# A change to a kernel

A Trainium2 kernel in raw Bass. Each change is traced through the code before it is run; then its result is given, and at the end why.

## The inputs

From the reference program:

~~~python
D_MODEL = 1024
BATCH = 1
SEQ = 128
DEPTH = 1
DEC_BATCH = 1
DEC_SEQ = 512
PAST_LEN = 128
GRID_W = 64
D_MIX = D_MODEL
D_RWKV = D_MIX // 2
D_HYENA = D_MIX - D_RWKV
RWKV_HEAD = 64
RWKV_HEADS = D_RWKV // RWKV_HEAD
DECAY_LORA = 64
ICLR_LORA = 64
GATE_LORA = 128
HYENA_ORDER = 2
FILTER_BANDS = 8
FILTER_EMB = 1 + 2 * FILTER_BANDS
FILTER_HIDDEN = 64
DECAY_TARGET = 1e-2
FAST_DECAY_PCT = 0.3
SLOW_DECAY_PCT = 1.5
N_KEYS = 128
N_EXPERTS = N_KEYS * N_KEYS
PEER_HEADS = 8
PEER_TOPK = 16
PEER_DKEY = 256
PEER_HALF = PEER_DKEY // 2
PEER_CHUNK = 128
D_IN = 3 * D_RWKV + 3 * D_HYENA
EPS = 1e-6
GN_EPS = 64e-5
kernel_name = 'hymba_rwkv7_hyena_peer_diffusion_step'
~~~

The reference program's inputs, by name, type and shape:

~~~text
x_prompt: float32 [1, 128, 1024]
x_sample: float32 [1, 512, 1024]
state_rwkv: float32 [1, 1, 2, 8, 64, 64]
c: float32 [1, 1024]
c_ctx: float32 [1024]
w_ada: float32 [1, 1024, 6144]
b_ada: float32 [1, 6144]
norm_mix: float32 [1, 1024]
norm_ffn: float32 [1, 1024]
w_in: float32 [1, 1024, 3072]
conv_w: float32 [1, 3, 3072]
w_out: float32 [1, 1024, 1024]
rwkv_w0: float32 [1, 2, 512]
rwkv_w1: float32 [1, 2, 1024, 64]
rwkv_w2: float32 [1, 2, 64, 512]
rwkv_a0: float32 [1, 2, 512]
rwkv_a1: float32 [1, 2, 1024, 64]
rwkv_a2: float32 [1, 2, 64, 512]
rwkv_g1: float32 [1, 1024, 128]
rwkv_g2: float32 [1, 128, 512]
rwkv_k_k: float32 [1, 512]
rwkv_k_a: float32 [1, 512]
rwkv_r_k: float32 [1, 2, 8, 64]
rwkv_ln_w: float32 [1, 512]
rwkv_ln_b: float32 [1, 512]
hy_f_w1: float32 [1, 17, 64]
hy_f_b1: float32 [1, 64]
hy_f_w2: float32 [1, 64, 64]
hy_f_b2: float32 [1, 64]
hy_freq: float32 [1, 2, 64]
hy_f_w3: float32 [1, 64, 2048]
hy_bias: float32 [1, 2, 512]
hy_norm: float32 [1, 512]
peer_wq: float32 [1, 1024, 2048]
peer_keys: float32 [1, 2, 8, 128, 128]
peer_u: float32 [1, 16384, 1024]
peer_v: float32 [1, 16384, 1024]
final_norm: float32 [1024]
~~~

## The kernel

This version passes the check below. Parts that the changes do not touch are left out, as marked.

~~~python
import math
from contextlib import ExitStack
import numpy as np
import concourse.bass as bass
from concourse import mybir
F32 = mybir.dt.float32
U32 = mybir.dt.uint32
ALU = mybir.AluOpType
ACT = mybir.ActivationFunctionType
AX = mybir.AxisListType
P = 128
D = 1024
KD = D // P
LC, LL = 128, 512
T = LC + LL
NT = T // P
NLT = LL // P
# ... lines 18 to 25 left out
EXPH, TOPK, NKEY = 8, 16, 128
# ... lines 27 to 31 left out
SB = 53200
# ... lines 33 to 36 left out
        self.eng, self.chain, self.count, self.last, self.offset, self.passed = eng, chain, {}, None, 0, None
    def do(self, ins, sem=None):
        sem = sem or self.chain
        ins.then_inc(sem, 1)
        self.count[id(sem)] = self.count.get(id(sem), 0) + 1
        self.last = (sem, self.count[id(sem)])
    def settle(self):
        if isinstance(self.offset, int):
            self.eng.wait_ge(self.last[0], self.last[1] + self.offset)
        else:
            self.eng.wait_ge(self.last[0], self.last[1] + self.offset)
            self.eng.sem_inc(self.passed, 1)
RING = 8
# ... lines 50 to 58 stand in the diff
def context_slots():
    slots, last, uses, out = 2 * CR, {}, {}, []
    for n in range(2 * SLOTS):
        k = n % CR if n < WIDE_FROM else (n - WIDE_FROM) % slots if n < WIDE_TO else (n - WIDE_TO) % CR
        out.append((k, last.get(k), uses.get(k, 0) + 1))
        last[k], uses[k] = n, uses.get(k, 0) + 1
    return out, [uses[k] for k in range(CR, slots)]
# ... lines 66 to 77 stand in the diff
ROUND = 1.5 * 2.0 ** 23
TWO_PI = (6.28125, 2 * math.pi - 6.28125)
PI_IN = 3.1415925
PREP_PE = (1, 3, 7, 8, 9, 10, 11)
PREP_ACT = {1: 1, 2: 1, 4: 1, 5: 2, 7: 1, 8: 1, 9: 1, 10: 1, 11: 1}
PREP_DVE = {2: 2, 3: 2, 4: 3, 5: 2, 6: 1}
def weight_chunks():
    order = [("ada", j) for j in range(4)]
# ... lines 86 to 88 left out
def program(nc, a, outs):
# ... lines 90 to 93 left out
    with ExitStack() as ctx:
        def sem(name):
            return ctx.enter_context(nc.semaphore(name))
        arena = ctx.enter_context(nc.sbuf_tensor("arena", [P, SB], F32))
        ps = ctx.enter_context(nc.psum_tensor("ps", [P, 8, 512], F32))
        def at(off, *shape):
            n = int(np.prod(shape))
            v = arena[:, off:off + n]
            if len(shape) == 2:
                v = v.rearrange("p (a b) -> p a b", b=shape[1])
            elif len(shape) == 3:
                v = v.rearrange("p (a b c) -> p a b c", b=shape[1], c=shape[2])
            elif len(shape) == 4:
                v = v.rearrange("p (a b c d) -> p a b c d", b=shape[1], c=shape[2], d=shape[3])
            return v
# ... lines 109 to 118 left out
        x = keep(NT, D)
# ... lines 120 to 129 left out
        rw = Region(w_end, SB)
# ... lines 131 to 142 left out
        sc = Region(rw.at_, SB)
# ... lines 144 to 147 left out
        wsg, av, pi_, pinv, pex = (sc(DR) for _ in range(5))
        kd2, bt2 = ([sc(DR), two(DR)] for _ in range(2))
# ... lines 150 to 166 left out
        hx = Region(x.offset, x.offset + NT * D)
# ... lines 168 to 179 left out
        wc = [at(x.offset, KD, 512), at(hT_at + D, KD, 512), at(hv.offset + 3 * DR, KD, 512)]
        wq_in, wq_turn = (2, 1, 0, 2), (2, 2, 2, 3)
        xc = at(x.offset + 4 * D, D)
        g2_c = rkv[:, 0, 0, :]
        cs_ = Region(rw.at_, sc_end)
        keyT_c = cs_(2 * EXPH, NKEY)
        keyN_c = cs_(2 * EXPH, NKEY)
        scx = at(keyN_c.offset, 2 * EXPH, NKEY)
        mixT = cs_(KD, P)
        hT_c = cs_(KD, P)
        gbc_c = cs_(D)
        omul_c = cs_(DR)
        qbuf_c = cs_(2, P)
        h2_c = at(hv.offset + DR, D)
# ... lines 194 to 197 left out
        rt = Region(hT_at + D, hT_at + KD * T)
        ts_c, tp_c, ti_c, tj_c = (rt(EXPH, TOPK) for _ in range(4))
# ... lines 200 to 204 left out
        gring_c = [at(x.offset + i * D, D) for i in range(CR)] + [at(w_end + i * D, D) for i in range(CR)]
        acc_c = [at(x.offset + 4 * D, D), at(hT_at + 4 * D, D)]
        junk_c = [v.bitcast(mybir.dt.bfloat16)[:, 0:D] for v in acc_c]
        hTl = at(hT_at, KD, LL)
        g2 = at(rw.at_, DR)
        hy = Region(w_end, rw.at_)
        gf = hy(2, 2, 4, DR)
        yf = hy(2, 4, DR)
        hy.at_ += 2 * NLT * DR
        htmp = hy(2, DR)
# ... lines 215 to 221 stand in the diff
        acc = pr(2, D)
# ... lines 223 to 230 stand in the diff
        iota128 = pr(P)
        keyT = at(gmat.offset, 2 * EXPH, NKEY)
        qbuf = at(gmat.offset + 2 * EXPH * NKEY, 2, ND)
        assert gmat.offset + 2 * EXPH * NKEY + 2 * LL <= SB - WBUF * KD * 512
# ... lines 235 to 240 stand in the diff
        ts, tp, ti, tj = (tk(EXPH, TOPK) for _ in range(4))
        tp, ti = tp.bitcast(U32), ti.bitcast(U32)
        wall = tk(GT - 1, SLOTS)
        ids = tk(GT - 1, SLOTS).bitcast(U32)
        iota16 = tk(TOPK)
        dots = tk(SLOTS)
        coef = tk(SLOTS)
        tsum = tk(2 * EXPH)
# ... lines 249 to 251 left out
        hbias = at(rw.at_ + DR, 2 * DR)[0:1, :]
        yf_0 = at(hv.offset + 3 * DR, 2, 4, DR)
        fw3_1 = at(yf_0.offset + 2 * 4 * DR, 2 * DR)
        htmp_0 = at(hT_at, 2, DR)
        fw3_0 = at(hT_at + 2 * DR, 2 * DR)
        win = at(hT_at + 4 * DR, NLT, DR)
        hbias_0 = at(kk_row.offset, DR)[0:1, :]
        hr = Region(ident.offset + P + NT * D, ident.offset + P + NT * D + KD * T)
# ... lines 260 to 275 stand in the diff
        ftab = at(ring_at + KD * 512, 2, 4, DR)
        itab = at(ring_at + 2 * KD * 512, 2, 4, DR)
        gfs = [at(ring_at, 2, 4, DR), gf[:, 1, :, :, :]]
        xn = at(w_end, NT, D)
        s = {}
        def S(name):
            if name not in s:
                s[name] = sem(name)
            return s[name]
# ... lines 285 to 289 left out
        u_here = [sem(f"u_here{i}") for i in range(UB)]
        v_here = [sem(f"v_here{i}") for i in range(VB)]
        c_here = [sem(f"c_here{i}") for i in range(CR)] + row_here[0:CR]
        cw = [sem(f"cw_loaded{i}") for i in range(2)] + [S("ld_xc")]
        spill = nc.dram_tensor("x_spill", (P, NT, D), F32, kind="Internal").ap()
        hv_away = nc.dram_tensor("hv_away", (P, NLT, 3, DR), F32, kind="Internal").ap()
        wl = [sem(f"w_loaded{i}") for i in range(WBUF)]
        def w_free(eng, w):
            kind, j = w
            eng.wait_ge(*{"ada": (S("ada_mm"), j + 1), "in": (S("in_mm"), 4 * j + 4),
# ... lines 300 to 305 stand in the diff
            sp.dma_start(x[:, 0, :], a["x_prompt"][0]).then_inc(S("ld_x"), 16)
            sp.dma_start(cols, a["rows"][0:128, :]).then_inc(S("ld_small"), 16)
            sp.dma_start(colsB, a["rows"][128:256, :]).then_inc(S("ld_small"), 16)
            sp.dma_start(ident, a["ident"]).then_inc(S("ld_small"), 16)
            sp.dma_start(fold, a["fold"]).then_inc(S("ld_small"), 16)
            sp.dma_start(x[:, 1:NT, :], a["x_sample"][0].rearrange("(t p) d -> p t d", p=P)).then_inc(S("ld_x"), 16)
            src = {"ada": a["w_ada"], "in": a["w_in"], "out": a["w_out"], "wq": a["peer_wq"]}
# ... lines 313 to 319 stand in the diff
                    sp.dma_start(lora1[:, :, 256:384], a["rwkv_g1"][0].rearrange("(k p) n -> p k n", p=P)).then_inc(S("ld_lora"), 16)
                if n == 6:
                    sp.wait_ge(S("xn_ok"), 1)
                    for dst, srcv in ((win_c, a["window"][:, 0, :]), (zT[0:17, :], a["zT"]), (fw1[0:17, :], a["hy_f_w1"][0]), (fw2[0:64, :], a["hy_f_w2"][0]),
                                      (fw3_c[0:64, :], a["hy_f_w3"][0]), (fctx, a["fctx"]), (ictx, a["ictx"]),
                                      (hbias_c, a["hy_bias"][0].rearrange("o n -> (o n)").unsqueeze(0))):
                        sp.dma_start(dst, srcv).then_inc(S("ld_hc"), 16)
# ... lines 327 to 391 left out
            sp.dma_start(hbias, a["hy_bias"][0].rearrange("o n -> (o n)").unsqueeze(0)).then_inc(S("ld_hy"), 16)
# ... lines 393 to 418 left out
            def load_u(i):
                sp.dma_start(us[i % UB], a["uT"][i].rearrange("p (k e) -> p k e", e=P)).then_inc(u_here[i % UB], 16)
            def load_v(i):
                sp.dma_start(vs[i % VB], a["peer_v"][0, P * i:P * i + P, :]).then_inc(v_here[i % VB], 16)
            sp.wait_ge(S("hTd_ok"), 1)
            sp.dma_start(iota128, a["iota128"]).then_inc(S("ld_io128"), 16)
            sp.wait_ge(S("c_used"), 2 * SLOTS)
            for i in range(UB):
                load_u(i)
# ... lines 428 to 444 stand in the diff
                sp.wait_ge(S("y_ok"), t + 1)
                dst = y_prompt[0] if t == 0 else y_sample[0, P * (t - 1):P * t, :]
                sp.dma_start(dst, yo[t]).then_inc(S("out_state"), 16)
            sp.wait_ge(S("out_state"), 16 * (16 + NT))
        @block.tensor
        def _(pe):
            pe.wait_ge(S("ld_small"), 64)
# ... lines 452 to 612 left out
            def spread(src_col, c, bank):
                for k in range(KD):
                    m = pe.matmul(ps[:, bank + k // 4, P * (k % 4):P * (k % 4) + P],
                                  mod[:, src_col + k, c:c + 1].to_broadcast([P, P]), ident, start=True, stop=True)
                return m
            def context_tile():
                spread(16, 0, 6).then_inc(S("gate_mm"), 1)
# ... lines 620 to 648 left out
                def scores_c(n):
# ... lines 650 to 652 left out
                    pe.matmul(ps[:, 4 + n % 2, 0:NKEY], qbuf_c[:, n % 2, :], keyT_c[:, n, :], start=True, stop=True).then_inc(S("sc_mm"), 1)
# ... lines 654 to 670 left out
            def begin(n):
                first = prepare(n)
                for _ in range(7):
# ... lines 674 to 790 left out
            nf = ng = nu = ni = 2
# ... lines 792 to 802 left out
            def spectra(v):
                n = ng
# ... lines 805 to 821 left out
            ng = spectra(yf_0)
# ... lines 823 to 830 left out
            ng = spectra(yf)
            pe.wait_ge(S("hv_in"), 16)
            for o in range(2):
                if o:
                    pe.wait_ge(S("hz_ok"), ni)
                pe.wait_ge(S("hg_ok"), ng)
# ... lines 837 to 859 left out
            spread(16, 1, 0).then_inc(S("gate_mm"), 1)
            pe.wait_ge(S("gate_ok"), 2)
# ... lines 862 to 891 left out
            for n in range(4 * EXPH):
                j, f = divmod(n, 4)
                half = hTl[:, :, LL - ND:LL] if n < 2 * EXPH else hTl[:, :, 0:LL - ND]
# ... lines 895 to 898 left out
                for k in range(KD):
                    m = pe.matmul(ps[:, n % 2, 0:ND], ring[slot_of["wq", j]][:, k, P * f:P * f + P], half[:, k, :], start=(k == 0), stop=(k == KD - 1))
# ... lines 901 to 903 left out
            scores(4 * EXPH - 1)
            pe.wait_ge(S("q_ok"), 6 * EXPH)
            for t in range(1, GT):
                for g in range(2):
                    i = 2 * (t - 1) + g
                    if i >= 2:
                        pe.wait_ge(S("h2_ok"), i - 1)
# ... lines 911 to 919 stand in the diff
                    pe.wait_ge(S("gel_ok"), i - 1)
                for k in range(KD):
                    m = pe.matmul(ps[:, 4 + i % 2, 0:ND], us[i % UB][:, k, :], hTd[:, k, :], start=(k == 0), stop=(k == KD - 1))
                m.then_inc(S("s_mm"), 1)
# ... lines 924 to 943 stand in the diff
            pe.wait_ge(S("h2_ok"), 2 * (GT - 1))
            hidden(0)
            hidden(1)
            pe.wait_ge(S("sc_ok"), 6 * EXPH)
            for d in range(2):
                pe.wait_ge(S("sl_ok"), d + 1)
                for e in range(3):
                    m = pe.transpose(ps[:, 6 + d, P * e:P * e + P], edd[:, d, e, :], ident)
                m.then_inc(S("sl_mm"), 1)
# ... lines 953 to 965 stand in the diff
        def _(act):
            own = Own(act, S("act_ch"))
            A = act.activation
            act.wait_ge(S("cols_ok"), 1)
            own.do(A(csil[:, :, :].rearrange("p a b -> p (a b)"), cols[:, 48:64], ACT.Sigmoid), S("sig_c"))
            def norm_sq(first):
                for t in range(NT):
# ... lines 973 to 984 left out
            def ada_out(j):
# ... lines 986 to 988 left out
                own.do(A(ada_row[:, j % 2, :], ps[:, 6 + j % 2, :], ACT.Copy), S("ada_row"))
# ... lines 990 to 992 left out
            def rows_out(c):
                for t in range(NT):
# ... lines 995 to 997 left out
                    own.do(A(dst, ps[:, 4 + i % 2, :], ACT.Copy), S("u_ok"))
            for n in range(NIN):
# ... lines 1000 to 1004 left out
                A(yT[:, c % 2, f, LC:T], ps[:, n % 2, :], ACT.Copy, scale=w1)
                own.do(A(yT[:, c % 2, f, 0:LC], ps[:, 2 + n % 2, 0:LC], ACT.Copy, scale=w1), S("conv_mid"))
# ... lines 1007 to 1022 left out
            lora_out(1, 1, 3, aloT, ACT.Copy)
            lora_out(2, 4, 5, gateT, ACT.Sigmoid)
            for o in range(2):
                act.wait_ge(S("hg_mm"), o + 1)
                own.do(A(gf_c[:, o, :, :], ps[:, 6:8, :], ACT.Copy), S("hg_ok"))
# ... lines 1028 to 1034 left out
            def prepare(n):
# ... lines 1036 to 1051 left out
                for p in range(PAIRS):
                    act.wait_ge(S("r_tr"), 4 * n + p + 1)
                    own.do(A(tt2[n % 2][:, p, :, :].rearrange("p a b -> p (a b)"), ps[:, 7 * (p % 2), :], ACT.Copy), S("r_tt"))
# ... lines 1055 to 1057 left out
            def start_x(n):
# ... lines 1059 to 1061 left out
                own.do(A(zz[:, :, 0, :, :].rearrange("p u i j -> p u (i j)"), pex.rearrange("p (u x) -> p u x", x=P), ACT.Copy), S("r_x0"))
            def begin(n):
                first = prepare(n)
                for _ in range(10):
                    next(first)
                start_x(n)
            def norm2_sq(part, tiles):
# ... lines 1069 to 1071 left out
                lo, hi = tiles[0][1], tiles[-1][1] + 1
                own.do(A(stat[:, 16 + lo:16 + hi], stat[:, 8 + lo:8 + hi], ACT.Sqrt), S("root_ok"))
            def context_tile():
                act.wait_ge(S("gate_mm"), 1)
                own.do(A(gbc_c, ps[:, 6:8, :].rearrange("p a b -> p (a b)"), ACT.Copy), S("gate_ok"))
                act.wait_ge(S("mixc_T"), 1)
                own.do(A(mixT[:, 4:8, :].rearrange("p a b -> p (a b)"), ps[:, 3, :], ACT.Copy), S("mixc_ok"))
# ... lines 1079 to 1081 left out
                own.do(A(mixT[:, 0:4, :].rearrange("p a b -> p (a b)"), ps[:, 2, :], ACT.Copy), S("mixc_ok"))
                act.wait_ge(S("x2c_ok"), 2)
                norm2_sq(0, [((xc, h2_c), 0)])
                for g in range(4):
                    act.wait_ge(S("key_mm"), g + 1)
                    own.do(A(keyT_c[:, 4 * g:4 * g + 4, :].rearrange("p a b -> p (a b)"), ps[:, g, :], ACT.Copy), S("key_ok"))
# ... lines 1088 to 1092 left out
                def scores_c(n):
                    act.wait_ge(S("sc_mm"), n + 1)
                    own.do(A(scx[:, n, :], ps[:, 4 + n % 2, 0:NKEY], ACT.Copy), S("sc_ok"))
                for n in range(2 * EXPH):
# ... lines 1097 to 1099 left out
                    own.do(A(qbuf_c[:, n % 2, :], ps[:, 2 + n % 2, 0:LC], ACT.Copy), S("q_ok"))
# ... lines 1101 to 1104 left out
                own.do(A(h2_c, ps[:, 6:8, :].rearrange("p a b -> p (a b)"), ACT.Copy), S("h2c_ok"))
            begin(0)
            for n, (t, d) in enumerate(UNITS):
                chained = n != 1 and n + 1 < len(UNITS)
                act.wait_ge(S("r_s2"), n + 1)
                own.do(A(zz[:, :, 1, :, :].rearrange("p u i j -> p u (i j)"), ps[:, 0, :].rearrange("p (u x) -> p u x", x=P), ACT.Copy), S("r_x0"))
                ahead = prepare(n + 1 if chained else len(UNITS))
                for l in range(LEVELS):
                    for g in range(2):
                        act.wait_ge(S("r_lv"), 12 * n + 2 * l + g + 1)
                        own.do(A(zz[:, 2 * g:2 * g + 2, 0:2, :, :].rearrange("p u k i j -> p u (k i j)"),
                                 ps[:, 1 + 3 * g, :].rearrange("p (u x) -> p u x", u=2), ACT.Copy), S("r_lvx"))
                        if l < LEVELS - 1:
                            own.do(A(zz[:, 2 * g:2 * g + 2, 2:4, :, :].rearrange("p u k i j -> p u (k i j)"),
                                     ps[:, 2 + 3 * g, :].rearrange("p (u x) -> p u x", u=2), ACT.Copy), S("r_lvn"))
                        for _ in range(PREP_ACT.get(2 * l + g, 0)):
# ... lines 1121 to 1124 left out
                for i in range(2):
                    q = slice(64 * i, 64 * i + 64)
                    m = A(hc[q, :, :, 64 * i:64 * i + 64], ps[q, 2:4, :].rearrange("p c (a b) -> p c a b", b=P)[:, :, :, 64 * i:64 * i + 64], ACT.Copy)
# ... lines 1128 to 1137 left out
            def mix_out(which):
                for k in range(4):
                    act.wait_ge(S("yb_T" if which else "ya_T"), k + 1)
                    own.do(A(hTl[:, 4 * which + k, :], ps[:, 2 + k % 2, :], ACT.Copy), S("mix_ok"))
            ng = 2
            for o in range(2):
                for k in range(NLT):
                    act.wait_ge(S("hg_mm"), ng + 1)
                    b = 4 + 2 * (ng % 2)
                    own.do(A(gfs[o][:, :, k, :], ps[:, b:b + 2, :], ACT.Copy), S("hg_ok"))
                    ng += 1
# ... lines 1149 to 1151 left out
                if o == 0:
                    mix_out(0)
                    act.wait_ge(S("c_used"), SLOTS)
                    A(dots_c, dots_c, ACT.Gelu).then_inc(S("gelu_ok"), 1)
# ... lines 1156 to 1162 left out
            act.wait_ge(S("gate_mm"), 2)
            own.do(A(gbc, ps[:, 0:2, :].rearrange("p a b -> p (a b)"), ACT.Copy), S("gate_ok"))
            act.wait_ge(S("x2_ok"), 2 * NLT)
            norm2_sq(1, [((xl[:, t, :], xn2[:, t, :]), 1 + t) for t in range(NLT)])
            for g in range(4):
                act.wait_ge(S("key_mm"), 4 + g + 1)
                own.do(A(keyT[:, 4 * g:4 * g + 4, :].rearrange("p a b -> p (a b)"), ps[:, g, :], ACT.Copy), S("key_ok"))
# ... lines 1170 to 1173 left out
            def route_exp(n):
                act.wait_ge(S("top_sub"), n)
                A(tsf, tsf, ACT.Exp).then_inc(S("top_exp"), 1)
            def sc_out(n):
                act.wait_ge(S("sc_mm"), 2 * EXPH + n + 1)
                if n < 2 * EXPH:
                    if n >= 4:
                        act.wait_ge(S("s1_ok"), n - 3)
                    own.do(A(sc_a[:, n % 4, :, :].rearrange("p t k -> p (t k)"), ps[:, 6, 0:ND], ACT.Copy), S("sc_ok"))
                else:
                    A(sc_b[0][:, n - 2 * EXPH, :], ps[:, 6, 0:P], ACT.Copy)
                    own.do(A(sc_b[1][:, n - 2 * EXPH, :], ps[:, 6, P:2 * P], ACT.Copy), S("sc_ok"))
            def q_out(n):
                act.wait_ge(S("q_mm"), 2 * EXPH + n + 1)
                if n >= 2:
                    act.wait_ge(S("sc_mm"), 2 * EXPH + n - 1)
                own.do(A(qbuf[:, n % 2, :], ps[:, n % 2, 0:ND], ACT.Copy), S("q_ok"))
                if n >= 1:
# ... lines 1192 to 1219 stand in the diff
            def fin_root(t):
                act.wait_ge(S("sq_mean"), 8 + t + 1)
                A(stat[:, 16 + t:17 + t], stat[:, 8 + t:9 + t], ACT.Sqrt).then_inc(S("root_ok"), 1)
            gelu_out(0)
            gelu_out(1)
            for d in range(2):
                act.wait_ge(S("sl_mm"), d + 1)
                A(slot5[:, 0:2, d, :], ps[:, 6 + d, 0:2 * P].rearrange("p (a b) -> p a b", b=P), ACT.Copy)
# ... lines 1228 to 1240 stand in the diff
                        route_exp(nr)
                        nr += 1
                    m = (t - 1) * 2 * SLOTS + SLOTS
                    if rows_by(i) >= m > rows_by(i - 1):
                        act.wait_ge(S("g_used"), m)
                        A(dots, dots, ACT.Gelu).then_inc(S("gelu_ok"), 1)
                if i in FIN_AT:
                    fin_square(FIN_AT[i])
# ... lines 1249 to 1257 left out
        def _(dve):
# ... lines 1259 to 1270 left out
            def norm_rows(first):
                dve.wait_ge(S("sq_ok"), NT * (first + 1))
                own.do(V.tensor_scalar(stat[:, 8:8 + NT], stat[:, 0:NT], 1.0 / D, EPS, ALU.mult, ALU.add), S("sq_mean"))
# ... lines 1274 to 1280 left out
            def mod_out(j):
                dve.wait_ge(S("ada_T"), j + 1)
                o = mod[:, 4 * j:4 * j + 4, :]
                own.do(V.tensor_tensor(o, ps[:, 6 + j % 2, 0:8].rearrange("p (a b) -> p a b", b=2),
                                       cols[:, 4 * j:4 * j + 4].unsqueeze(2).to_broadcast([P, 4, 2]), ALU.add), S("mod_ok"))
            def amplitude(scale, gain):
                own.settle()
                own.do(V.scalar_tensor_tensor(amp, mod[:, scale:scale + KD, :], 1.0,
                                              cols[:, gain:gain + KD].unsqueeze(2).to_broadcast([P, KD, 2]),
# ... lines 1290 to 1364 left out
            for t in range(NT):
                k = KK[:, t, :].rearrange("p (h j) -> p h j", j=HD)
                own.do(V.tensor_tensor(k, k, bon[:, t, :].unsqueeze(2).to_broadcast([P, HEADS, HD]), ALU.mult))
# ... lines 1368 to 1429 left out
            def mask(n, p):
# ... lines 1431 to 1433 left out
                V.tensor_tensor(lm[:, 2 * p:2 * p + 2, :, :].rearrange("p h (m e) t -> p h m (e t)", e=2),
                                ps[:, b:b + 2, 0:2 * P].rearrange("p h (m x) -> p h m x", m=2),
                                lmask[:, d, 0:2, :].rearrange("p a b -> p (a b)").unsqueeze(1).unsqueeze(1).to_broadcast([P, 2, 2, P]), ALU.mult)
                own.do(V.tensor_tensor(zz[:, p, 2, :, :], ps[:, b:b + 2, 2 * P:2 * P + CH],
                                       lmask[:, d, 2:3, :].to_broadcast([P, 2, CH]), ALU.mult), S("r_mask"))
            def begin(n):
                first = prepare(n)
                for _ in range(10):
# ... lines 1442 to 1444 left out
            def group_norm(lo, hi):
                Yh = Y[:, lo:hi, :].rearrange("p t (h j) -> p (t h) j", j=HD)
                Kh = KK[:, lo:hi, :].rearrange("p t (h j) -> p (t h) j", j=HD)
                nt = hi - lo
                TH = nt * HEADS
                mu, var = vec["gn_mu"][:, 0:TH], KK[:, 0, 0:TH]
                bc = lambda v: v.unsqueeze(2).to_broadcast([P, TH, HD])
# ... lines 1452 to 1457 left out
                dve.wait_ge(S("root_ok"), (4 if lo == 0 else 6))
                chain(V.reciprocal(mu, var))
                chain(V.tensor_tensor(Yh, Yh, bc(mu), ALU.mult))
                over = lambda v: v.unsqueeze(1).to_broadcast([P, nt, DR])
                Yt, Kt = Y[:, lo:hi, :], KK[:, lo:hi, :]
                chain(V.tensor_tensor(Yt, Yt, over(vec["ln_w"]), ALU.mult))
                chain(V.tensor_tensor(Yt, Yt, over(vec["ln_b"]), ALU.add))
                for t in range(lo, hi):
                    own.do(V.tensor_tensor(KK[:, t, :].rearrange("p (h j) -> p h j", j=HD), rkv[:, t, 2, :].rearrange("p (h j) -> p h j", j=HD),
                                           bon[:, t, :].unsqueeze(2).to_broadcast([P, HEADS, HD]), ALU.mult))
                own.settle()
                chain(V.tensor_tensor(Yt, Yt, Kt, ALU.add))
                for t in range(lo, hi):
                    dve.wait_ge(S("g_mm"), t + 1)
                    own.do(V.tensor_tensor(Y[:, t, :], Y[:, t, :], ps[:, t % 2, :], ALU.mult), S("gm_ok"))
            def norm2_rows(part, tiles):
                lo, hi = tiles[0][2], tiles[-1][2] + 1
                a8, a16, a24 = (stat[:, c + lo:c + hi] for c in (8, 16, 24))
                dve.wait_ge(S("n2_sq"), hi)
                own.do(V.tensor_scalar(a8, stat[:, lo:hi], 1.0 / D, EPS, ALU.mult, ALU.add), S("sq_mean"))
# ... lines 1478 to 1482 left out
            def stage1(vals, done):
                for half in range(2):
                    o = slice(8 * half, 8 * half + 8)
# ... lines 1486 to 1490 left out
                    if half:
# ... lines 1492 to 1497 left out
            def context_tile():
# ... lines 1499 to 1501 left out
                dve.wait_ge(S("gate_ok"), 1)
# ... lines 1503 to 1514 left out
            def top_of(vals, n, width_v, width_i):
                for half in range(2):
                    o = slice(8 * half, 8 * half + 8)
# ... lines 1518 to 1533 left out
                    if not half:
# ... lines 1535 to 1542 left out
            def route(sv, si, sif, cand, ts, tp, ti, tj, tsum, iota, to_i, to_j, eid, ids):
                onehot = at(cand.offset, EXPH, TOPK, TOPK)
                pairs = at(cand.offset, EXPH, PAIRED)
                low, tail, first = (at(cand.offset + EXPH * PAIRED + i * SLOTS, EXPH, TOPK) for i in range(3))
# ... lines 1547 to 1549 left out
                V.tensor_tensor(pairs[:, :, 0:TOPK], s0[:, :, 0:1].to_broadcast([P, EXPH, TOPK]), s1, ALU.add)
                V.tensor_tensor(pairs[:, :, TOPK:PAIRED - 8].rearrange("p h (a b) -> p h a b", b=8), s0[:, :, 1:8].unsqueeze(3).to_broadcast([P, EXPH, 7, 8]),
                                s1[:, :, 0:8].unsqueeze(2).to_broadcast([P, EXPH, 7, 8]), ALU.add)
                own.do(V.tensor_tensor(pairs[:, :, PAIRED - 8:PAIRED], s0[:, :, 8:TOPK], s1[:, :, 0:1].to_broadcast([P, EXPH, 8]), ALU.add))
# ... lines 1554 to 1568 left out
                V.scalar_tensor_tensor(f3(tail), f3(tj), float(PAIRED // 8 - 1), f3(low), ALU.is_equal, ALU.mult)
                V.tensor_scalar(f3(first), f3(tj), 1.0, 8.0, ALU.is_equal, ALU.mult)
# ... lines 1571 to 1584 left out
                for e, pos, to in ((0, pa, to_i), (1, pb, to_j)):
                    own.do(V.tensor_tensor(onehot, pos[:, :, :].unsqueeze(3).to_broadcast([P, EXPH, TOPK, TOPK]),
                                           iota.unsqueeze(1).unsqueeze(1).to_broadcast([P, EXPH, TOPK, TOPK]), ALU.is_equal))
# ... lines 1588 to 1590 left out
                    own.do(V.tensor_tensor(onehot, onehot, sf4[:, :, e, :].unsqueeze(2).to_broadcast([P, EXPH, TOPK, TOPK]), ALU.mult))
# ... lines 1592 to 1599 left out
                if ids is not None:
                    own.do(V.scalar_tensor_tensor(eid, to_i, float(NKEY), to_j, ALU.mult, ALU.add))
# ... lines 1602 to 1608 left out
            def route_sub(ts, tsum, done):
                V.tensor_tensor(ts, ts, tsum[:, 0:EXPH].unsqueeze(2).to_broadcast([P, EXPH, TOPK]), ALU.subtract).then_inc(S(done), 1)
            def route_gate(ts, tsum, to, done=None):
                chain(V.tensor_reduce(tsum[:, 0:EXPH], ts, AX.X, ALU.add))
                chain(V.reciprocal(tsum[:, EXPH:2 * EXPH], tsum[:, 0:EXPH]))
                own.do(V.tensor_tensor(to.rearrange("p (h k) -> p h k", k=TOPK), ts,
                                       tsum[:, EXPH:2 * EXPH].unsqueeze(2).to_broadcast([P, EXPH, TOPK]), ALU.mult), done)
                own.settle()
            c_rows = [0]
            def context_rows():
                for c in range(2 * SLOTS):
# ... lines 1620 to 1628 left out
                    slot, dst = gring_c[k], acc_c[c % 2]
                    if e == 0:
                        m = V.scalar_tensor_tensor(junk_c[c % 2], slot, 1.0, h2_c, ALU.mult, ALU.mult, accum_out=dots_c[:, m:m + 1])
                    elif m < 2:
                        m = V.tensor_scalar(dst, slot, coef_c[:, m:m + 1], None, ALU.mult)
                    else:
                        m = V.scalar_tensor_tensor(dst, slot, coef_c[:, m:m + 1], dst, ALU.mult, ALU.add)
# ... lines 1636 to 1638 left out
                own.do(V.tensor_tensor(h2[:, 0, :], acc_c[0], acc_c[1], ALU.add), S("c_sum"))
# ... lines 1640 to 1642 left out
            def aside(n, l):
                if n in (2, 3):
                    for _ in range(2 if l % 2 else 3):
                        next(croute, None)
                if n >= 4:
                    for _ in range(UNIT_ROWS.get(l, 0)):
                        next(crow, None)
            begin(0)
            for n, (t, d) in enumerate(UNITS):
# ... lines 1652 to 1660 left out
                for l in range(LEVELS):
                    for g in range(2):
                        for _ in range(PREP_DVE.get(2 * l + g, 0)):
# ... lines 1664 to 1666 left out
                for i in range(2):
                    q = slice(64 * i, 64 * i + 64)
                    for c in range(2):
                        V.tensor_tensor(gblk[q, c, :, 64 * i:64 * i + 64],
                                        ps[q, 7 * c, :].rearrange("p (a b) -> p a b", b=P)[:, :, 64 * i:64 * i + 64],
                                        i64[q, :].unsqueeze(1).to_broadcast([64, PAIRS, HD]), ALU.add)
# ... lines 1673 to 1684 left out
                for k, c in enumerate((0, 1) if d == 0 else (1, 0)):
# ... lines 1686 to 1688 left out
                    own.do(V.tensor_tensor(st[:, d, :, :], st[:, d, :, :], pc[:, :, c:c + 1].to_broadcast([P, PAIRS, P]), ALU.mult), S("r_st"))
# ... lines 1690 to 1698 left out
                if n == 3:
                    for _ in croute:
# ... lines 1701 to 1704 left out
            def rows_c(k):
                for _ in range(k):
# ... lines 1707 to 1724 left out
            ng = 2 + 2 * NLT
            dve.wait_ge(S("hv_in"), 16)
            for o in range(2):
                dve.wait_ge(S("hg_mm"), ng)
                dve.wait_ge(S("hg_ok"), ng)
# ... lines 1730 to 1749 left out
            dve.wait_ge(S("gate_ok"), 2)
# ... lines 1751 to 1764 left out
            for r in range(2 * EXPH):
                dve.wait_ge(S("sc_ok"), 2 * EXPH + r + 1)
                stage1([(sc_a[:, r % 4, t, :], sv[:, 2 + t, r, :], si[:, 2 + t, r, :]) for t in range(2)], "s1_ok")
                rows_c(2 if r < 2 else 1)
            for _ in crow:
                pass
            own.settle()
            rown = own
            def row(n):
# ... lines 1774 to 1776 left out
                    dve.wait_ge(S("g_used"), n - 1)
            def gather_row(n):
                t, e, m = n // (2 * SLOTS), n // SLOTS % 2, n % SLOTS
                if e and m == 0:
                    dve.wait_ge(S("s1_ok"), 2 * EXPH + sum(hi - lo for lo, hi in FIRST_STEPS.values()))
                    dve.wait_ge(S("gelu_ok"), t + 2)
                    rown.do(V.tensor_tensor(coef, dots, wall[:, t, :], ALU.mult))
                    rown.settle()
# ... lines 1785 to 1791 stand in the diff
                else:
                    V.scalar_tensor_tensor(acc[:, m % 2, :], slot, coef[:, m:m + 1], acc[:, m % 2, :],
                                           ALU.mult, ALU.add).then_inc(S("g_used"), 1)
                if e and m == SLOTS - 1:
                    dve.wait_ge(S("g_used"), n + 1)
                    rown.do(V.tensor_tensor(h2[:, 1 + t, :], acc[:, 0, :], acc[:, 1, :], ALU.add))
                    rown.settle()
            def split_gates(d):
                dve.wait_ge(S("slT_ok"), d + 1)
                w = gates[:, d, :]
                rown.do(V.tensor_copy(slot5[:, 2, d, :], w))
                rown.settle()
                rown.do(V.tensor_tensor(rest[:, d, :], w, slot5[:, 2, d, :], ALU.subtract))
                rown.settle()
                rown.do(V.tensor_copy(slot5[:, 3, d, :], rest[:, d, :]))
                rown.settle()
                rown.do(V.tensor_tensor(slot5[:, 4, d, :], rest[:, d, :], slot5[:, 3, d, :], ALU.subtract))
                rown.settle()
            def one_hots(g):
                q, k = divmod(g, GROUPS)
                d, c = divmod(GRP * k, P)
                if g >= 2:
                    dve.wait_ge(S("one_mm"), g - 1)
                col = lambda e, w: slot5[:, e, d, c:c + GRP].unsqueeze(1).to_broadcast([P, w, GRP])
# ... lines 1816 to 1832 stand in the diff
                    dve.wait_ge(S("v_mm"), ETILES)
                    of = ps[:, 2 * (t - GT):2 * (t - GT) + 2, :].rearrange("p a b -> p (a b)")
                else:
                    of = h2[:, t, :]
                rown.do(V.tensor_tensor(yo[t], of, g2bc[:, min(t, 1), :], ALU.mult))
                rown.settle()
                V.tensor_tensor(xr[:, t, :], xr[:, t, :], yo[t], ALU.add).then_inc(S("x2_ok"), 1)
            def fin_mean(t):
                dve.wait_ge(S("n2_sq"), NT + t + 1)
                V.tensor_scalar(stat[:, 8 + t:9 + t], stat[:, t:t + 1], 1.0 / D, EPS, ALU.mult, ALU.add).then_inc(S("sq_mean"), 1)
            def fin_norm(t):
                dve.wait_ge(S("root_ok"), 8 + t + 1)
                rown.do(V.reciprocal(stat[:, 24 + t:25 + t], stat[:, 16 + t:17 + t]))
                rown.settle()
                V.scalar_tensor_tensor(yo[t], xr[:, t, :], stat[:, 24 + t:25 + t], fnorm, ALU.mult, ALU.mult).then_inc(S("y_ok"), 1)
            def route_tile(t):
                return route(sv[:, t - 1, :, :], si[:, t - 1, :, :], sif, cand, ts, tp, ti, tj, tsum, iota16,
# ... lines 1850 to 1853 left out
                if t >= GT:
                    route_gate(ts, tsum, edd[:, t - GT, 2, :], S("sl_ok"))
                else:
                    route_gate(ts, tsum, wall[:, t - 1, :])
            for t in (3, 4):
                for _ in route_tile(t):
                    pass
# ... lines 1861 to 1867 stand in the diff
            rown.settle()
            for d in range(2):
                split_gates(d)
                for g in range(d * GROUPS // 2, (d + 1) * GROUPS // 2):
                    one_hots(g)
            no, nr = GROUPS, 0
            parts = {}
# ... lines 1875 to 1877 left out
            for i in range(ETILES):
# ... lines 1879 to 1887 left out
                    fin_norm(FIN_AT[i - 2])
                for k, t in enumerate((1, 2)):
                    lo, hi = FIRST_STEPS[t]
                    if lo <= i < hi:
                        w = 2 * EXPH // (hi - lo)
                        first_stage(t, w * (i - lo), w * (i - lo) + w)
                    lo, hi = ROUTE_STEPS[t]
# ... lines 1895 to 1900 stand in the diff
                            next(parts[t], None)
                    if i == hi:
                        for _ in parts[t]:
                            pass
                        route_sub(ts, tsum, "top_sub")
                while nr < rows_by(i):
                    gather_row(nr)
# ... lines 1908 to 1918 left out
        def _(pool):
# ... lines 1920 to 1932 left out
            pool.tensor_copy(hTd, hTl[:, :, LL - ND:LL]).then_inc(S("hTd_ok"), 1)
            pool.wait_ge(S("x_out"), 16)
            for n in range(ROWS):
# ... lines 1936 to 1954 left out
OUTS = [(1, LC, D), (1, LL, D), (1, 1, 2, HEADS, HD, HD)]
# ... lines 1956 to 1958 left out
def layout(inputs):
# ... lines 1960 to 1965 left out
    before = [same & (i < j), same & (i > j)]
# ... lines 1967 to 1991 left out
    u = np.asarray(inputs["peer_u"])[0].reshape(ETILES, P, KD, P)
    arrays["uT"] = np.ascontiguousarray(u.transpose(0, 3, 2, 1)).reshape(ETILES, P, KD * P)
# ... lines 1994 to 2007 left out
~~~

## The check

Each version is built for the chip and then run in the instruction-level simulator with its race detector on. The run must end, and the outputs must be finite and agree with the reference within bounds. A version can fail by a data race, a semaphore race, a deadlock, NaN or inf, wrong values, a read of memory that it has not written, or a refusal by the build. The simulator fills memory that was never written with NaN and refuses most reads of bytes that still belong to an earlier tile.

## Change 1, to the kernel above

~~~diff
--- before.py
+++ after.py
@@ -50,9 +50,13 @@
 GT, ND = 3, 256
 ETILES = 128
 UB, VB, SBUFS, GRP = 3, 2, 4, 8
-QI = 32
 GROUPS = ND // GRP
-NPART = NKEY // QI
+PARTS = ((0, 56), (56, 16), (72, 56))
+GROWS = 72
+WIDEST = max(w for _, w in PARTS)
+FRONT = 4
+AHEAD = FRONT + SBUFS
+AHEAD_AT = {4: 2, 9: 3, 14: 4, 19: 5, 24: 6, 29: 7}
 ROWS = (GT - 1) * 2 * SLOTS
 CR = 4
 WIDE_FROM, WIDE_TO = 126, 238
@@ -66,12 +70,16 @@
 C_SLOTS, C_USES = context_slots()
 EARLY = 400
 def rows_by(i):
-    return max(0, min(EARLY, (i - 12) * EARLY // 83)) + max(0, min(ROWS - EARLY, (i - 95) * (ROWS - EARLY) // 31))
+    return max(0, min(EARLY, (i - 10) * EARLY // 85)) + max(0, min(ROWS - EARLY, (i - 95) * (ROWS - EARLY) // 28))
+def part_of(i):
+    return sum(i >= lo for lo, _ in PARTS[1:])
 def groups_by(i):
-    return min(NPART * GROUPS, GROUPS + GROUPS * (i // QI) + min(GROUPS, (i % QI + 1) * 8 // 7))
+    if i < 56:
+        return GROUPS + max(0, min(GROUPS, i - 17))
+    return min(3 * GROUPS, 2 * GROUPS + (i - 55) * GROUPS // 15)
 FIRST_STEPS = {1: (0, 4), 2: (24, 32)}
-ROUTE_STEPS = {1: (4, 12), 2: (44, 58)}
-ROUTE_AT = {3: 2 * EXPH + 10, 4: 2 * EXPH + 15}
+ROUTE_STEPS = {1: (4, 10), 2: (44, 54)}
+ROUTE_AT = 2 * EXPH + 10
 FIN_AT = {104: 0, 108: 1}
 OUT_ORDER = [(t, j) for j in range(2) for t in range(1, NT)]
 UNIT_ROWS = {0: 4, 1: 3} | {l: 1 for l in range(2, 16)}
@@ -215,7 +223,7 @@
         hnorm = hy(DR)
         gbc = at(gf.offset + 4 * D, D)
         omul = at(gf.offset + 5 * D, 2, DR)
-        gmat = at(SB - 2 * QI * ND, 2 * QI, ND)
+        gmat = at(SB - GROWS * ND, GROWS, ND)
         pr = Region(w_end, gmat.offset)
         h2 = pr(GT, D)
         hTd = pr(KD, ND)
@@ -223,8 +231,6 @@
         gring = pr(RING, D)
         xn2 = at(gring.offset, NLT, D)
         xl = at(gring.offset + NLT * D, NLT, D)
-        g2bc = pr(2, D)
-        sc_a = at(g2bc.offset, 4, 2, NKEY)
         sc_b = [at(gring.offset, 2 * EXPH, NKEY), at(acc.offset, 2 * EXPH, NKEY)]
         gates = pr(2, P)
         rest = pr(2, P)
@@ -235,6 +241,7 @@
         tk = Region(hv.offset + 3 * DR, hv.offset + NT * 3 * DR)
         cand = tk(EXPH, TOPK * TOPK)
         keyN = at(cand.offset, 2 * EXPH, NKEY)
+        sc_a = at(cand.offset, 4, 2, NKEY)
         sv = tk(NLT, 2 * EXPH, TOPK)
         si = tk(NLT, 2 * EXPH, TOPK).bitcast(U32)
         sif = tk(2 * EXPH, TOPK)
@@ -260,16 +267,19 @@
         sgel = hr(SBUFS, ND)
         half = lambda v, *dims: v.bitcast(mybir.dt.bfloat16).rearrange("p (a b c) -> p a b c", a=dims[0], b=dims[1], c=dims[2])
         one_j = half(hr(2 * P * GRP // 2), 2, P, GRP)
-        one_i = [half(hr(3 * QI * GRP // 2), 3, QI, GRP) for _ in range(2)]
-        same_i = half(hr(QI * GRP // 2), 1, QI, GRP)
+        one_at = [hr(3 * WIDEST * GRP // 2).offset for _ in range(2)]
+        one_i = [[half(at(o, 3 * w * GRP // 2), 3, w, GRP) for o in one_at] for _, w in PARTS]
+        same_at = hr(WIDEST * GRP // 2).offset
+        same_i = [half(at(same_at, w * GRP // 2), 1, w, GRP) for _, w in PARTS]
         iota8 = half(hr(P * GRP // 2), 1, P, GRP)
         slot5 = half(hr(5 * ND // 2), 5, 2, P)
-        junk = hr(D).bitcast(mybir.dt.bfloat16).rearrange("p (a b) -> p a b", b=D)
         us = [at(x.offset + i * D, KD, P) for i in range(UB)]
         vs = [at(x.offset + (UB + i) * D, D) for i in range(VB)]
         xr = at(gmat.offset, NT, D)
         fnorm = at(gmat.offset + NT * D, D)
-        yo = [at(gmat.offset + (NT + 1 + t if t < 2 else QI * ND // D + t - 2) * D, D) for t in range(NT)]
+        yo = [at(gmat.offset + n * D, D) for n in (6, 14, 7, 8, 9)]
+        g2bc = at(gmat.offset + 15 * D, 2, D)
+        front = gmat[:, 56:56 + FRONT, :]
         ring_at = SB - WBUF * KD * 512
         ring = [at(ring_at + i * KD * 512, KD, 512) for i in range(WBUF)]
         assert rw.at_ <= ring_at
@@ -300,6 +310,8 @@
                           "out": (S("out_mm"), NLT * (j + 1)), "wq": (S("q_mm"), 2 * EXPH + 4 * j + 4)}[kind])
         def w_wait(eng, w):
             eng.wait_ge(wl[slot_of[w]], 16 * (turn_of[w] + 1))
+        def sg(i):
+            return front[:, i, :] if i < FRONT else sgel[:, i % SBUFS, :]
         block = ctx.enter_context(nc.Block())
         @block.sync
         def _(sp):
@@ -313,7 +325,7 @@
             for n, (kind, j) in enumerate(WCH):
                 if kind == "out":
                     break
-                if n == 2:
+                if n == 8:
                     for d in range(2):
                         sp.dma_start(lora1[:, :, 64 * d:64 * d + 64], a["rwkv_w1"][0, d].rearrange("(k p) n -> p k n", p=P)).then_inc(S("ld_lora"), 16)
                         sp.dma_start(lora1[:, :, 192 - 64 * d:256 - 64 * d], a["rwkv_a1"][0, d].rearrange("(k p) n -> p k n", p=P)).then_inc(S("ld_lora"), 16)
@@ -428,17 +440,20 @@
             sp.wait_ge(S("c_sum"), 1)
             for i in range(VB):
                 load_v(i)
-            for i in range(ETILES):
-                if i + UB < ETILES:
+            for i in range(AHEAD):
+                sp.wait_ge(S("s_mm"), i + 1)
+                load_u(i + UB)
+            for i in range(2, ETILES):
+                if AHEAD <= i < ETILES - UB:
                     sp.wait_ge(S("s_mm"), i + 1)
                     load_u(i + UB)
-                if i >= 2 and i - 2 + VB < ETILES:
+                if i - 2 + VB < ETILES:
                     sp.wait_ge(S("v_mm"), i - 1)
                     load_v(i - 2 + VB)
                 if i == 100:
                     sp.wait_ge(S("x_out"), 16)
                     sp.wait_ge(S("xc_out"), 16)
-                    sp.wait_ge(S("a_ok"), (NPART - 1) * QI)
+                    sp.wait_ge(S("a_ok"), 96)
                     sp.dma_start(xr, spill).then_inc(S("ld_xr"), 16)
                     sp.dma_start(fnorm, a["final_norm"].partition_broadcast(P)).then_inc(S("ld_xr"), 16)
             for t in range(NT):
@@ -911,9 +926,6 @@
                     for k in range(4 * g, 4 * g + 4):
                         m = pe.transpose(ps[:, 4 + i % 2, P * (k % 4):P * (k % 4) + P], hTl[:, k, P * (t - 1):P * t], ident)
                     m.then_inc(S("h2_mm"), 1)
-            for c in range(2):
-                m = spread(40, c, 2 * c)
-            m.then_inc(S("gate_mm"), 1)
             def hidden(i):
                 pe.wait_ge(u_here[i % UB], 16 * (i // UB + 1))
                 if i >= 2:
@@ -924,20 +936,19 @@
             def back(i):
                 pe.wait_ge(v_here[i % VB], 16 * (i // VB + 1))
                 pe.wait_ge(S("a_ok"), i + 1)
-                if i == 0:
-                    pe.wait_ge(S("gate_ok"), 3)
                 for r in range(2):
                     for c in range(2):
-                        m = pe.matmul(ps[:, 2 * r + c, :], sgel[:, i % SBUFS, P * r:P * r + P], vs[i % VB][:, 512 * c:512 * c + 512],
+                        m = pe.matmul(ps[:, 2 * r + c, :], sg(i)[:, P * r:P * r + P], vs[i % VB][:, 512 * c:512 * c + 512],
                                       start=(i == 0), stop=(i == ETILES - 1))
                 m.then_inc(S("v_mm"), 1)
             def gate_group(g):
                 pe.wait_ge(S("one_ok"), g + 1)
                 if g >= 2:
                     pe.wait_ge(S("g_ev"), g - 1)
+                w = PARTS[g // GROUPS][1]
                 for c in range(GRP):
                     for k in range(3):
-                        m = pe.matmul(ps[:, 6 + g % 2, QI * c:QI * c + QI], one_j[:, g % 2, :, c], one_i[g % 2][:, k, :, c],
+                        m = pe.matmul(ps[:, 6 + g % 2, w * c:w * c + w], one_j[:, g % 2, :, c], one_i[g // GROUPS][g % 2][:, k, :, c],
                                       start=(k == 0), stop=(k == 2))
                 m.then_inc(S("one_mm"), 1)
             pe.wait_ge(S("hTd_ok"), 1)
@@ -953,13 +964,20 @@
             pe.wait_ge(S("slT_ok"), 2)
             for g in range(GROUPS):
                 gate_group(g)
+                if g in AHEAD_AT:
+                    hidden(AHEAD_AT[g])
             ng = GROUPS
             for i in range(2, ETILES):
-                hidden(i)
+                if i >= AHEAD:
+                    hidden(i)
                 back(i - 2)
                 while ng < groups_by(i - 2):
                     gate_group(ng)
                     ng += 1
+                if i in (96, 98):
+                    pe.wait_ge(S("g_ev"), 3 * GROUPS)
+                    pe.wait_ge(S("gate_ok"), 2 + (i - 96) // 2)
+                    spread(40, (i - 96) // 2, 6).then_inc(S("gate_mm"), 1)
             back(ETILES - 2)
             back(ETILES - 1)
         @block.scalar
@@ -1192,28 +1210,33 @@
                     sc_out(n - 1)
             for n in range(4 * EXPH):
                 q_out(n)
-                for t in (3, 4):
-                    if n == ROUTE_AT[t]:
-                        route_exp(t - 1)
+                if n == ROUTE_AT:
+                    route_exp(2)
             sc_out(4 * EXPH - 1)
             act.wait_ge(S("c_used"), WIDE_TO)
             for i in range(2 * (GT - 1)):
                 act.wait_ge(S("h2_mm"), 1 + i + 1)
                 own.do(A(h2[:, 1 + i // 2, 512 * (i % 2):512 * (i % 2) + 512], ps[:, 4 + i % 2, :], ACT.Copy), S("h2_ok"))
-            act.wait_ge(S("gate_mm"), 3)
-            own.do(A(g2bc[:, :, :].rearrange("p c n -> p (c n)"), ps[:, 0:4, :].rearrange("p a b -> p (a b)"), ACT.Copy), S("gate_ok"))
+            route_exp(3)
             def gelu_out(i):
                 act.wait_ge(S("s_mm"), i + 1)
-                if i >= SBUFS:
+                if i >= AHEAD:
                     act.wait_ge(S("v_mm"), i - SBUFS + 1)
-                A(sgel[:, i % SBUFS, :], ps[:, 4 + i % 2, 0:ND], ACT.Gelu).then_inc(S("gel_ok"), 1)
+                A(sg(i), ps[:, 4 + i % 2, 0:ND], ACT.Gelu).then_inc(S("gel_ok"), 1)
             def gates_out(g):
                 act.wait_ge(S("one_mm"), g + 1)
                 q, k = divmod(g, GROUPS)
-                if q >= 2:
-                    act.wait_ge(S("a_ok"), QI * (q - 1))
-                A(gmat[:, QI * (q % 2):QI * (q % 2) + QI, GRP * k:GRP * k + GRP], ps[:, 6 + g % 2, 0:QI * GRP].rearrange("p (t i) -> p i t", i=QI),
+                lo, w = PARTS[q]
+                row = lo % GROWS
+                if q == 1:
+                    act.wait_ge(S("v_mm"), FRONT)
+                if q == 2:
+                    act.wait_ge(S("a_ok"), w)
+                A(gmat[:, row:row + w, GRP * k:GRP * k + GRP], ps[:, 6 + g % 2, 0:w * GRP].rearrange("p (t i) -> p i t", i=w),
                   ACT.Copy).then_inc(S("g_ev"), 1)
+            def gate_out(c):
+                act.wait_ge(S("gate_mm"), 3 + c)
+                own.do(A(g2bc[:, c, :], ps[:, 6:8, :].rearrange("p a b -> p (a b)"), ACT.Copy), S("gate_ok"))
             def fin_square(t):
                 act.wait_ge(S("x2_ok"), 2 * NLT + t + 1)
                 A(yo[t], xr[:, t, :], ACT.Square, accum_out=stat[:, t:t + 1]).then_inc(S("n2_sq"), 1)
@@ -1228,13 +1251,18 @@
                 A(gates[:, d, :], ps[:, 6 + d, 2 * P:3 * P], ACT.Copy).then_inc(S("slT_ok"), 1)
             for g in range(GROUPS):
                 gates_out(g)
+                if g in AHEAD_AT:
+                    gelu_out(AHEAD_AT[g])
             ng, ne, nr = 2, GROUPS, 4
             for i in range(ETILES):
                 while ng < min(i + 3, ETILES):
-                    gelu_out(ng)
+                    if ng >= AHEAD:
+                        gelu_out(ng)
                     while ne < groups_by(ng - 2):
                         gates_out(ne)
                         ne += 1
+                    if ng in (96, 98):
+                        gate_out((ng - 96) // 2)
                     ng += 1
                 for t in range(1, GT):
                     if i == ROUTE_STEPS[t][1]:
@@ -1785,7 +1813,7 @@
                 row(n)
                 slot = gring[:, n % RING, :]
                 if e == 0:
-                    V.scalar_tensor_tensor(junk[:, m % 2, :], slot, 1.0, h2[:, 1 + t, :], ALU.mult, ALU.mult,
+                    V.scalar_tensor_tensor(slot.bitcast(mybir.dt.bfloat16)[:, 0:D], slot, 1.0, h2[:, 1 + t, :], ALU.mult, ALU.mult,
                                            accum_out=dots[:, m:m + 1]).then_inc(S("g_used"), 1)
                 elif m < 2:
                     V.tensor_scalar(acc[:, m, :], slot, coef[:, m:m + 1], None, ALU.mult).then_inc(S("g_used"), 1)
@@ -1816,17 +1844,20 @@
                 V.tensor_tensor(one_j[:, g % 2, :, :], iota8[:, 0, :, :], col(1, P), ALU.is_equal)
                 if g >= 1:
                     dve.wait_ge(S("one_ok"), g)
-                rown.do(V.tensor_tensor(same_i[:, 0, :, :], iota8[:, 0, QI * q:QI * q + QI, :], col(0, QI), ALU.is_equal))
+                lo, w = PARTS[q]
+                rown.do(V.tensor_tensor(same_i[q][:, 0, :, :], iota8[:, 0, lo:lo + w, :], col(0, w), ALU.is_equal))
                 rown.settle()
-                V.tensor_tensor(one_i[g % 2], same_i.to_broadcast([P, 3, QI, GRP]),
-                                slot5[:, 2:5, d, c:c + GRP].unsqueeze(2).to_broadcast([P, 3, QI, GRP]), ALU.mult).then_inc(S("one_ok"), 1)
+                V.tensor_tensor(one_i[q][g % 2], same_i[q].to_broadcast([P, 3, w, GRP]),
+                                slot5[:, 2:5, d, c:c + GRP].unsqueeze(2).to_broadcast([P, 3, w, GRP]), ALU.mult).then_inc(S("one_ok"), 1)
             def weigh(i):
                 dve.wait_ge(S("gel_ok"), i + 1)
-                dve.wait_ge(S("g_ev"), GROUPS * (i // QI + 1))
-                V.tensor_tensor(sgel[:, i % SBUFS, :], sgel[:, i % SBUFS, :], gmat[:, i % (2 * QI), :], ALU.mult).then_inc(S("a_ok"), 1)
+                dve.wait_ge(S("g_ev"), GROUPS * (part_of(i) + 1))
+                V.tensor_tensor(sg(i), sg(i), gmat[:, i % GROWS, :], ALU.mult).then_inc(S("a_ok"), 1)
             def fin_sum(t):
                 if t == 0:
                     dve.wait_ge(S("ld_xr"), 32)
+                if t < 2:
+                    dve.wait_ge(S("gate_ok"), 3 + t)
                 if t == 2:
                     dve.wait_ge(S("a_ok"), ETILES)
                 if t >= GT:
@@ -1861,7 +1892,6 @@
                 route_sub(ts, tsum, "top_sub")
                 gate_tile(t, t - 1)
             dve.wait_ge(S("h2_ok"), 2 * (GT - 1))
-            dve.wait_ge(S("gate_ok"), 3)
             dve.wait_ge(S("ld_io128"), 16)
             dve.wait_ge(S("hTd_ok"), 1)
             rown.do(V.tensor_copy(iota8[:, 0, :, :], iota128.unsqueeze(2).to_broadcast([P, P, GRP])))
@@ -1895,6 +1925,7 @@
                     if i == hi + 1:
                         gate_tile(t, 4 + k)
                     if i == lo:
+                        rown.settle()
                         parts[t] = route_tile(t)
                     if lo <= i < hi:
                         for _ in range(64 // (hi - lo)):
~~~

### Trace

1. Hunks in order.
- Constants: `PARTS` (0,56),(56,16),(72,56); `GROWS` 72; `FRONT` 4; `AHEAD` 8.
- `rows_by`, `part_of`, `groups_by` and the route steps are rewritten.
- Layout: `gmat` becomes 72 rows of 256; `g2bc` leaves `pr` for `gmat`; `sc_a` goes onto `cand`; `one_i` and `same_i` get one view per part; `junk` goes; `yo` and `front` are set.
- `sg(i)` is added; the lora1 load moves from n==2 to n==8.
- SP: `load_u` runs ahead; the xr wait becomes `a_ok` 96.
- PE: the early spread goes; `hidden(2..7)` sits among the first groups; group width follows the part; spreads to banks 6 and 7 come at i 96 and 98.
- ACT: `route_exp(3)` moves; `gelu_out`, `gates_out` and `gate_out` change.
- DVE: the dot product writes bf16 into its own slot; `one_hots`, `weigh`, `fin_sum` and a `settle` change.

2. Space. `gmat` starts at 53200-18432=34768, which is 2048 lower. `pr` loses 2048 words of room and also 2048 words of `g2bc`, so its fit is unchanged. In `hr` the old sizes were 2*384+128+1024=1920 words; the new ones are 2*672+224=1568. The `keyT`/`qbuf` assert gets easier. ACT writes `keyT` only after its `x2_ok` wait, so the lower address is taken after the mixing work.

3. Rows of `gmat`. Part 0 fills rows 0..55, part 1 fills 56..71, and part 2 has row = 72%72 = 0, rows 0..55. `weigh` uses `i % 72`: i=55 gives 55, i=71 gives 71, i=127 gives 55. Part 2 waits `a_ok` 56, so weigh(0..55) have read. Group products need 8*56=448 columns, inside a 512-column bank.

4. Does `front` collide? It is rows 56..59, words SB-4096..SB-3072, formerly the top ring slot. `gelu_out(0)` waits `s_mm` 1, and hidden(0) comes on PE after all wq matmuls; the Trainium skill (TensorE page) states that matmuls complete in program order. Part 0 never reaches row 56. Part 1 overwrites the rows only after `act.wait_ge(S("v_mm"), FRONT)`, meaning back(0..3) have finished reading. This closes.

5. `sgel` reuse. i=4..7 take slots 0..3 first. i=8 takes slot 0 after `v_mm` 5, which is back(4); i=127 takes slot 3 after `v_mm` 124, which is back(123), the previous tenant. No gap.

6. Ahead pipeline. PE after group 4 runs hidden(2), needing u_here[2] and gel_ok 1; ACT does gelu(2) after gates_out(4). After g=9, hidden(3) needs load_u(3), issued on s_mm 1. hidden(7), after g=29, needs load_u(7), issued on s_mm 5. SP's first loop ends at s_mm 8, which needs no v load beyond 0 and 1. It loads u up to 10; the second loop loads 11 (i=8) to 127 (i=124). load_v(2..127) waits v_mm 1..126. No cycle.

7. Group schedule. groups_by(17)=32, (18)=33, (49)=64, (55)=64, (56)=66, (70)=96. weigh(56) needs g_ev 64, due by i=49; weigh(72) needs 96, due by i=70. ACT at i=56 waits `a_ok` 56, and weigh(55) needs gel_ok 56 and g_ev 32, both already issued. Part 2 has a step of three groups at i=63 (64+17 after 64+14). `one_hots(g)` waits one_mm g-1, so the third of a step needs the first of that step, which PE issues after back(63) and hence after weigh(63). If DVE weighs i before making the groups of i, this runs. The DVE call sites stand in lines 1879 to 1887, which are left out, so it stays a residual doubt.

8. One-hot buffers at a part change: g=32 writes the narrower view of one_at[0] after one_mm 31, which covers group 30, the last reader. `same_i` waits one_ok g. `iota8` slices 0:56, 56:72 and 72:128 fit. Shapes agree on PE: a moving operand of w columns, output w.

9. Gate broadcast. PE at i=96 waits g_ev 96, so banks 6 and 7 are empty, then spreads; gate_mm reaches 3. ACT's gate_out(0) at ng=96 waits 3 and writes words 15D..16D, rows 60..63. PE has passed back(94), hence a_ok 95, and those rows were last read by weigh(60..63). i=98 waits gate_ok 3 before refilling the banks. Cycle? ACT sits at outer i=94; DVE needs gel_ok 95 for weigh(94), given at ng=94. The dots Gelu for m=384 falls at rows_by(92)=385, before gate_out. It closes. `fin_sum(0)` and `(1)` wait gate_ok 3 and 4, the counts that exist.

10. Tail buffers. xr and fnorm take rows 0..23, read by weigh(72..95); `a_ok` 96 covers them. yo[0] takes rows 24..27, read by weigh(96..99). Is the DVE write at about i=104 ordered? It is the same in-order engine, and gather rows at four per trip after i=95 settle on later instructions (`g_used`, n-1). yo[1] is rows 56..59, long dead; yo[2..4] are rows 28..39, and `fin_sum(2)` waits a_ok 128. g2bc at rows 60..67 overlaps none.

11. `sc_a` on `cand` lies over `keyN`. ACT has waited key_mm 8 before any sc_out, so PE has read the keys. stage1 consumes all 16 before `route`, and `own.settle()` stands between. The context route has finished by n==3.

12. In-place bf16 output: element k reads bytes 4k..4k+3 and writes 2k..2k+1, so the write trails. With two tensor inputs, the Trainium skill (VectorE page) excludes the split-port mode that would break an overlap. The slot refill still follows `g_used`. The output is SBUF and is thrown away.

13. Route timing. Route 1 ends at i=10 and rows_by(10)=0, rows_by(11)=4. Route 2 ends at 54; row 256 comes at i=65. sc_b[1] lies on acc, read until i=31; the first acc write, n=128, comes at i=38. route_exp(3) now follows the h2 copies, which need PE scores and DVE stage1, both before route(4). gate_mm and gate_ok 3 have no early waiter left. EARLY is reached at i=95 and ROWS at i=123.

14. lora1 at n==8 is still before the "out" break. Its PE wait and the chunk order are left out; nothing printed shows a cycle.

15. Weighing. No printed line gives a failure. The riskiest new access is `front` inside `gmat`, closed by the `v_mm` wait; the residual risk is a hang from the three-group step or the late lora load. A pass is forecast.

Verdict before the run: it passes the check (chance of passing: 75 in 100).

### Result

The version passed the check. It also gave the right result on a Trainium2 chip.

## Why change 1 passed

A near version failed with a data race:

~~~text
RaceCondition: Single-core race (core 0)
READ(arena) without proper synchronization with prior op WRITE(arena) which is DVE instruction #1552, but this READ is only synchronized with DVE instructions through #1551.
Prior Instruction I-17032 : DVE MaxIndex wait:S[dve_ch]>=475 out=[dt.uint32@arena_set+15624:[[53200, 128], [1, 8]]] in=[dt.float32@arena_set+14600:[[53200, 128], [1, 8]], dt.float32@arena_set+27204:[[53200, 128], [1, 128]]] 
Current Instruction I-17039 : DVE TensorCopy out=[dt.float32@arena_set+16448:[[53200, 128], [1, 256]]] in=[dt.uint32@arena_set+15424:[[53200, 128], [1, 256]]]  update:S[dve_ch]++1
~~~

From that version to this one:

~~~diff
--- before.py
+++ after.py
@@ -1926,4 +1926,5 @@
                         gate_tile(t, 4 + k)
                     if i == lo:
+                        rown.settle()
                         parts[t] = route_tile(t)
                     if lo <= i < hi:
~~~

The fragile place is the start of `route_tile(1)` in the expert loop. `FIRST_STEPS[1]` is (0, 4), four rows per trip, so trip 3 does rows 12 to 15. `ROUTE_STEPS[1]` starts at 4, and its opening copy reads all 256 indices of `si`.

In the kernel before, the old `groups_by` already added groups in trips 0 to 4, and each `one_hots` runs `rown.settle()`. That likely covered the index writes before the copy; the call sites are left out. The new `groups_by` stays at 32 through i=17, so no `one_hots` comes in trips 3 or 4. `rows_by` is 0 until i=11.

The near version's message fits. The TensorCopy reads 256 words from 15424. The MaxIndex wrote 8 words at 15624, offset 200, which is row 12, second half, the first row of trip 3. The read was synchronized only through #1551 and the write is #1552. The added `rown.settle()` at `i == lo` waits for the last increment that `rown` has recorded, whichever semaphore carried it, and covers the write.

The deciding rule: a Vector instruction that reads what an earlier Vector instruction wrote needs a wait that covers the write, or an explicit drain, in between; the Trainium skill (VectorE page) says that the automatic DRAIN after each op does not make a same-engine read-after-write safe. The message applies it here.

The trace in hindsight. The forecast was right. Its reasons missed the place the near version broke. Step 1 lists the `settle`, but no later step asks what it orders. Step 13 checks route 1's end at 10, never its start at 4 against first-stage rows ending at 3. Step 7 computes groups_by(17)=32 without noticing that it removes the settles of the early trips.

The pass in the simulator and on the chip settles the hang doubts of steps 7 and 14 for this version. Step 7 rested on the left-out DVE call sites, step 14 on the left-out lora wait and chunk order.

To carry over. When a schedule change moves work that contains a wait on its own engine, list what that wait also ordered for its neighbours. Check that each same-engine read of just-written data still has a wait that covers the write, or an explicit drain, ahead of it.
